# A change to a kernel

A Trainium2 kernel in Tile. Each change is traced through the code before it is run; then its result is given, and at the end why.

## The inputs

From the reference program:

~~~python
D_MODEL = 1024
BATCH = 1
SEQ = 2048
DEPTH = 1
D_MIX = 2 * D_MODEL
D_ATT = D_MIX // 2
ATT_HEAD_DIM = 64
ATT_HEADS = D_ATT // ATT_HEAD_DIM
ATT_STEPS = 128
DILATIONS = (1, 4, 16)
D_SSM = D_MIX - D_ATT
SSM_HEAD_DIM = 64
SSM_HEADS = D_SSM // SSM_HEAD_DIM
SSM_GROUPS = 2
SSM_STATE = 128
CONV_WIDTH = 4
CHUNK = 128
D_CONV = D_SSM + 2 * SSM_GROUPS * SSM_STATE
D_IN_PROJ = 4 * D_ATT + D_SSM + D_CONV + SSM_HEADS
SPLITS = (D_ATT, 2 * D_ATT, 3 * D_ATT, 4 * D_ATT, 4 * D_ATT + D_SSM, 4 * D_ATT + D_SSM + D_CONV)
NORM_EPS = 1e-5
kernel_name = 'hybrid_dilated_attn_ssd_block'
_drawn_inputs = setup_inputs
def setup_inputs(seed: int = 0) -> dict:
    key = jax.random.key(seed)
    ks = jax.random.split(key, 14)
    beta = (8.0 * DEPTH) ** -0.25
    f32 = jnp.float32
    x = jax.random.normal(ks[0], (BATCH, SEQ, D_MODEL), f32)
    col_scale = np.ones((D_IN_PROJ,), np.float32)
    col_scale[2 * D_ATT:3 * D_ATT] = beta
    col_scale[4 * D_ATT + D_SSM:4 * D_ATT + 2 * D_SSM] = beta
    w_in = jax.random.normal(ks[1], (DEPTH, D_MODEL, D_IN_PROJ), f32) * (D_MODEL ** -0.5) * jnp.asarray(col_scale)
    conv_w = jax.random.normal(ks[2], (DEPTH, CONV_WIDTH, D_CONV), f32) * (CONV_WIDTH ** -0.5)
    conv_b = 0.02 * jax.random.normal(ks[3], (DEPTH, D_CONV), f32)
    dt0 = jnp.exp(jax.random.uniform(ks[4], (DEPTH, SSM_HEADS), f32, math.log(1e-3), math.log(1e-1)))
    dt_bias = dt0 + jnp.log(-jnp.expm1(-dt0))
    a_log = jnp.log(jax.random.uniform(ks[5], (DEPTH, SSM_HEADS), f32, 1.0, 16.0))
    d_skip = 1.0 + 0.1 * jax.random.normal(ks[6], (DEPTH, SSM_HEADS), f32)
    att_norm_g = 1.0 + 0.1 * jax.random.normal(ks[7], (DEPTH, D_ATT), f32)
    ssm_norm_g = 1.0 + 0.1 * jax.random.normal(ks[8], (DEPTH, D_SSM), f32)
    w_out = jax.random.normal(ks[9], (DEPTH, D_MIX, D_MODEL), f32) * (D_MIX ** -0.5) * beta
    ln_g = 1.0 + 0.1 * jax.random.normal(ks[10], (DEPTH, D_MODEL), f32)
    ln_b = 0.02 * jax.random.normal(ks[11], (DEPTH, D_MODEL), f32)
    return {'x': x, 'w_in': w_in, 'conv_w': conv_w, 'conv_b': conv_b, 'dt_bias': dt_bias,
            'a_log': a_log, 'd_skip': d_skip, 'att_norm_g': att_norm_g, 'ssm_norm_g': ssm_norm_g,
            'w_out': w_out, 'ln_g': ln_g, 'ln_b': ln_b}
def setup_inputs(seed=0):
    import zlib
    import numpy as np
    out = dict(_drawn_inputs(seed))
    spreads = {}
    factors = {'conv_b': 3.806, 'ln_b': 2.849, 'd_skip': 2.683}
    for name, (base, spread) in spreads.items():
        noise = np.random.default_rng([zlib.crc32(name.encode()), seed]).standard_normal(out[name].shape)
        drawn = base * np.exp(spread * noise) if base else spread * noise
        out[name] = __import__('jax').numpy.asarray(drawn.astype(out[name].dtype))
    for name, factor in factors.items():
        out[name] = (out[name] * factor).astype(out[name].dtype)
    return out
~~~

## The kernel

This version passes the check below. Parts that the changes do not touch are left out, as marked.

~~~python
from contextlib import ExitStack
import numpy as np
import concourse.bass as bass
import concourse.tile as tile
from concourse import mybir
from concourse._compat import with_exitstack
F32 = mybir.dt.float32
F32R = mybir.dt.float32r
AF = mybir.ActivationFunctionType
OP = mybir.AluOpType
PSUM = bass.MemoryType.PSUM
DRAM = bass.MemoryType.DRAM
S = 2048
D = 1024
NR = 16
NJ = 128
BIG = 1.0e30
EPS = 1e-5
RR = [4 * (r % 4) + r // 4 for r in range(NR)]
OPTS = dict(schedule_with_timeline_sim=True)
ALPHA = float(np.float32(2.0 ** 0.25))
@with_exitstack
def hybrid_layer(ctx, tc, xT, xc, w52, wv, convw, convb, dtb, alog, dskp, gcol, wout,
                 lng, lnb, tabs, cst, out):
    nc = tc.nc
    def dap(t, off, ap):
        return bass.AP(tensor=t.tensor, offset=t.offset + off, ap=ap)
    ORDER = [*range(8, 16), *range(8)]
    consts = ctx.enter_context(tc.tile_pool(name="consts", bufs=1))
    dram = ctx.enter_context(tc.tile_pool(name="scr", bufs=1, space=DRAM))
    def dtile(name, shape):
        return dram.tile(shape, F32, name=name, tag=name)
    d_qh = [dtile(f"d_qh{i}", [128, S]) for i in range(8)]
    d_ql = [dtile(f"d_ql{i}", [128, S]) for i in range(8)]
    d_kh = [dtile(f"d_kh{i}", [128, S]) for i in range(8)]
    d_kl = [dtile(f"d_kl{i}", [128, S]) for i in range(8)]
    d_za = [dtile(f"d_za{i}", [128, S]) for i in range(8)]
    d_v = [dtile(f"d_v{d}", [16, 128, D]) for d in range(3)]
    d_wc = dtile("d_wc", [12, 7, 128, 1024])
    d_dt = dtile("d_dt", [128, 16, 16])
    d_xs = [dtile(f"d_xs{g}", [16, 128, 4, 128]) for g in range(2)]
    d_zs = [dtile(f"d_zs{g}", [16, 128, 2, 4, 64]) for g in range(2)]
    d_T = {(p, n): dtile(f"d_T{p}{n}", [2, 128, 4, 512]) for p in range(2)
           for n in ("B11", "B21", "B22", "T1", "T2", "T3", "T4")}
    d_cu = [dtile(f"d_cu{i}", [128, 2, 512]) for i in range(12)]
    d_bc = [dtile(f"d_bc{g}", [128, 16, 2, 128]) for g in range(2)]
# ... lines 47 to 55 stand in the diff
    ident = consts.tile([128, 128], F32, name="ident")
    one = consts.tile([128, 1], F32, name="one")
    nc.gpsimd.memset(one, 1.0)
    epst = consts.tile([128, 1], F32, name="epst")
    nc.gpsimd.memset(epst, EPS)
    gc = consts.tile([128, 16], F32, name="gc")
    gn = consts.tile([128, 16], F32, name="gn")
    def evac(i, o, a):
        if i % 2:
            nc.vector.tensor_copy(o, a)
        else:
            nc.scalar.copy(o, a)
    LEFT = ("B11", "T1", "B21", "T2", "B22", "T4", "T3")
    f2 = lambda a: a.rearrange("p r j -> p (r j)")
    c2 = ctx.enter_context(ExitStack())
    with ExitStack() as c1:
# ... lines 72 to 84 left out
        def sums_part(pool, k, r, c):
            b11, b12, b21, b22 = r[0][:, 0:512], r[0][:, 512:1024], r[1][:, 0:512], r[1][:, 512:1024]
            nm, o, a, b = (("T1", b11, b12, b11), ("T3", b12, b22, b12), ("T2", b22, b22, b11),
                           ("T4", b21, b22, b21))[c]
            nc.vector.tensor_tensor(o, a, b, op=OP.subtract)
            t = pool.tile([128, 2, 512], F32R, name="to", bufs=6)
# ... lines 91 to 131 stand in the diff
            nc.vector.scalar_tensor_tensor(t[:, 1], raw, g, t[:, 0].bitcast(F32), op0=OP.mult, op1=OP.subtract)
            nc.sync.dma_start(d_wo[e][:, :, hf * 512:hf * 512 + 512], t.bitcast(F32))
        with tc.tile_pool(name="ts", bufs=1, reuse_waits="tile") as ts, \
                tc.tile_pool(name="xp", bufs=1, reuse_waits="tile") as xp, \
                tc.tile_pool(name="vp", bufs=1, side="right", reuse_waits="tile") as vp:
            xh, xl = [[None, None] for k in range(8)], [[None, None] for k in range(8)]
# ... lines 138 to 143 left out
            def load_v(pc, k):
                c0, w = COLS[pc]
                vh, vl = [vp.tile([128, 272], F32R, name=f"v{p}{k}")[:, 0:w] for p in "hl"]
                raw = vp.tile([128, 272], F32, name="vraw", bufs=5)[:, 0:w]
                nc.sync.dma_start(raw, wv[:, k, c0:c0 + w])
                nc.scalar.copy(vh, raw)
                nc.gpsimd.tensor_tensor(vl, raw, vh.bitcast(F32), op=OP.subtract)
                vw[k] = (vh, vl)
            def v_mm(ps, pc, r, k):
                s = slice(r % 8 * NJ, r % 8 * NJ + NJ)
# ... lines 154 to 183 left out
            for pc in range(4):
# ... lines 185 to 196 left out
                if pc == 0:
# ... lines 198 to 202 left out
                    nc.sync.dma_start(gc, gcol)
                    nc.vector.tensor_scalar(gn, gc, -1.0, None, op0=OP.mult)
# ... lines 205 to 211 left out
                if pc > 1:
                    for e in range(4 * pc - 8, 4 * pc - 4):
                        raw = ts.tile([128, 1024], F32, name="st", bufs=4)
                        nc.sync.dma_start(raw, wout[e * 128:(e + 1) * 128])
                        for hf in range(2):
                            split_w(e, hf, raw[:, 512 * hf:512 * hf + 512],
                                    ts.tile([128, 2, 512], F32R, name="to", bufs=6))
            nc.sync.dma_start(d_dt.rearrange("j r h -> j (r h)"), dtj)
        wp = c1.enter_context(tc.tile_pool(name="wp", bufs=7, reuse_waits="tile"))
# ... lines 221 to 246 stand in the diff
                def f():
                    T.append([tp.tile([128, 4, 512], F32R, name=f"T{nm}{x}") for x in "hl"])
                    for a, t in enumerate(T[-1]):
                        nc.gpsimd.dma_start(t.rearrange("p k t -> p (k t)"),
                                            d_T[p, nm][a].rearrange("p k t -> p (k t)"))
# ... lines 252 to 269 stand in the diff
                q[nm] = wr.tile([128, 4, 128], F32, name="wr")
                queue.dma_start(q[nm], d_us[h][ct] if out else w52[ct][:, 4 * h:4 * h + 4, :])
            def first():
                q["S1"] = wr.tile([128, 4, 128], F32, name="wr")
                load("A11", ct0, 0)
            if part:
                return q, [lambda: load("A11", ct0, 0), lambda: load("A12", ct0, 1), lambda: load("A22", ct1, 1)]
            return q, [first, lambda: load("A12", ct0, 1), lambda: load("A22", ct1, 1), lambda: load("A21", ct1, 0)]
        SUMS = (1, 3, 4, 6)
        def column_side(q, save=None):
            W = []
            tt = lambda o, a, b, op=OP.subtract: nc.vector.tensor_tensor(q[o], q[a], q[b], op=op)
            def slot():
                W.append(wp.tile([128, 2, 4, 128], F32R, name="w"))
            def two(i, nm):
                t = W[i]
                nc.scalar.copy(t[:, 0], q[nm])
                nc.gpsimd.tensor_tensor(t[:, 1], q[nm], t[:, 0].bitcast(F32), op=OP.subtract)
                if save is not None and i in SUMS:
                    nc.sync.dma_start(d_wc[save, i], t.bitcast(F32).rearrange("p a k c -> p (a k c)"))
            def sums():
                tt("S1", "A21", "A22", OP.add)
                tt("A21", "A11", "A21")
            steps = [[], [slot, lambda: two(0, "A11")], [sums, slot, slot, lambda: two(2, "A12")],
                     [lambda: two(1, "S1")], [lambda: tt("A11", "S1", "A11")],
                     [lambda: tt("A12", "A12", "A11"), slot, lambda: two(3, "A11")],
                     [slot, lambda: two(4, "A12")], [slot, lambda: two(5, "A22")], [slot, lambda: two(6, "A21")]]
            return W, [lambda fs=fs: [f() for f in fs] for fs in steps]
        def column_reload(u, q):
            W = []
            def step(i):
                t = wp.tile([128, 2, 4, 128], F32R, name="w")
                if i in SUMS:
                    nc.gpsimd.dma_start(t.rearrange("p a k c -> p (a k c)"), d_wc[u, i])
                else:
                    nm = {0: "A11", 2: "A12", 5: "A22"}[i]
                    nc.scalar.copy(t[:, 0], q[nm])
                    nc.gpsimd.tensor_tensor(t[:, 1], q[nm], t[:, 0].bitcast(F32), op=OP.subtract)
                W.append(t)
            return W, [lambda: None] + [lambda i=i: step(i) for i in range(7)]
        later, count = {}, [0]
        def after(n, f):
            later.setdefault(count[0] + n, []).append(f)
# ... lines 313 to 316 left out
        def products(W, T, fin, to=None):
            def mm(ps, i, start=True):
                w, (th, tl) = W[i], T[i]
                for k in range(4):
                    nc.tensor.matmul(ps, w[:, 0, k], th[:, k], start=start and k == 0, stop=False,
                                     skip_group_check=not start)
                    nc.tensor.matmul(ps, w[:, 0, k], tl[:, k], start=False, stop=False,
                                     skip_group_check=not start)
                    nc.tensor.matmul(ps, w[:, 1, k], th[:, k], start=False, stop=(k == 3),
                                     skip_group_check=not start)
# ... lines 327 to 330 left out
            def put(ci, q, a, e, op=OP.add):
                if to:
                    v = lambda x: x.rearrange("p (s j) -> p s j", j=NJ)
                    nc.vector.tensor_tensor(to(ci, q), v(a), v(e), op=op)
                else:
                    nc.vector.tensor_tensor(e, a, e, op=op)
                after(1, lambda: fin(ci, q, e))
# ... lines 338 to 341 left out
            mm(pc, 1)
            p5 = keep(pc)
            flush()
            mm(pb, 2)
            put(0, 0, pb, p1)
            flush()
            mm(pa, 3, False)
            u2 = keep(pa)
            flush()
            mm(pc, 4, False)
            put(0, 1, pc, u2)
            flush()
            mm(pd, 5)
            p4 = keep(pd)
            flush()
            mm(pa, 6, False)
            put(1, 1, pa, p5)
            put(1, 0, pa, p4, OP.subtract)
            flush()
        def fin_z(p, i):
            def f(ci, q, e):
                nc.scalar.activation(e, e, AF.Silu)
                s = 512 * (2 * p + q)
                nc.sync.dma_start(d_za[i + ci][:, s:s + 512], e)
            return f
        def fin_qk(p, i, scale):
            dh, dl = (d_kh, d_kl) if scale == 1.0 else (d_qh, d_ql)
            def f(ci, q, e):
                hi = ev.tile([128, 512], F32R, name="ev")
                nc.scalar.activation(hi, e, AF.Copy, scale=scale)
                nc.vector.scalar_tensor_tensor(e, e, scale, hi.bitcast(F32), op0=OP.mult, op1=OP.subtract)
                s = slice(512 * (2 * p + q), 512 * (2 * p + q) + 512)
                nc.sync.dma_start(dh[i + ci][:, s], hi.bitcast(F32))
                nc.sync.dma_start(dl[i + ci][:, s], e)
            return f
        def fin_zs(p, i):
# ... lines 378 to 384 stand in the diff
                    nc.sync.dma_start(dap(d_zs[i // 4], 256 * p + (i % 4 + ci) * 64,
                                          [[512, 128], [128 * 512, 16], [1, 64]]),
                                      t[ci].rearrange("p n r j -> p n (r j)"))
            return f
        def fin_u(i):
            def f(ci, q, e):
                nc.sync.dma_start(d_cu[i + ci][:, q], e)
            return f
        def conv_tile(i, U):
            u = cp.tile([128, 19, NJ], F32, name="U", bufs=2)
            for tb in range(2):
                nc.gpsimd.dma_start(u[:, 3 + tb:19:4, :], d_cu[i][:, tb].rearrange("p (s j) -> p s j", j=NJ))
            nc.gpsimd.dma_start(u[:, 0, 1:NJ], d_cu[i][:, 1, 3 * NJ:4 * NJ - 1])
            nc.gpsimd.memset(u[:, 0:3, 0:1], 0.0)
            U.append(u)
        def conv_fin(i, U):
            def f(ci, q, e):
                nc.vector.tensor_copy(U[ci][:, 1 + q, 1:NJ], U[ci][:, 17 + q, 0:NJ - 1])
                if (ci, q) in ((1, 0), (0, 1)):
                    for n, g in enumerate(conv_steps(U[ci], i + ci)):
                        after((0, 1, 2, 3, 5)[n] + 4 * ci, g)
            return f
        def conv_steps(U, i):
            acc = []
            def first():
                acc.append(cp.tile([128, NR, NJ], F32, name="acc", bufs=1))
                nc.scalar.activation(acc[0], U[:, 0:16, :], AF.Copy, scale=cw[:, i, 0:1])
            def tap(j):
                return lambda: nc.vector.scalar_tensor_tensor(acc[0], U[:, j:j + 16, :], cw[:, i, j:j + 1], acc[0],
                                                              op0=OP.mult, op1=OP.add)
            def last():
                o = U[:, 0:16, :].rearrange("p s j -> p (s j)").rearrange("p (n r j) -> p n r j", r=NR, j=8)
# ... lines 417 to 485 left out
        def copy_v(d, b):
            o = (b % 4 * 512 + b // 4 * 32, 8 * b)[d - 1]
            nc.gpsimd.dma_start(d_v[d][b], dap(d_v[0], o * D, [[128 * D, (4, 16)[d - 1]], [D, (32, 8)[d - 1]], [1, D]]))
# ... lines 489 to 602 left out
        def fin_o(i):
            def f(ci, q, e):
                n = 2 * i + ci
                nc.scalar.activation(e, e, AF.Copy, scale=msq[:, n:n + 1])
                nc.vector.scalar_tensor_tensor(e, X[n, q], ALPHA, e, op0=OP.mult, op1=OP.add)
                nc.sync.dma_start(d_o[n][:, 512 * q:512 * q + 512], e)
                row_load(rows_.index((n, q)) + 2)
# ... lines 610 to 615 left out
        jobs = [(0, x) for x in one_ + conv[4:]]
        jobs += [(1, x) for x in one_ + [conv[4], rest[0], conv[5]] + rest[1:]]
        jobs += [(2, x) for x in rest]
        jobs += [(3, ("o", i)) for i in range(8)]
        base = {"c": 40, "s": 32, "q": 0, "k": 8, "z": 24}
        cts = [(base[k] + i, base[k] + i + 1) if k != "o" else (2 * i, 2 * i + 1) for _, (k, i) in jobs]
        T, steps = token_side(0)
# ... lines 623 to 629 left out
            f()
        for f in prep[4:]:
            f()
        q, steps_ = column_load(*cts[1])
        for f in steps_:
            f()
# ... lines 636 to 642 stand in the diff
            sd = sds.enter_context(tc.tile_pool(name="sd", bufs=1, side="right", reuse_waits="tile"))
            H = [sd.tile([128, 512], F32, name=f"H{g}") for g in range(2)]
            def load(i):
                SSD[i] = ssd_load(*units[i])
            for i, at in enumerate(spots):
                n0 = at - count[0]
                after(n0 - 3, lambda i=i: load(i))
                for d, f in ((0, ssd1), (1, ssd2), (1, ssd3), (3, ssd4), (4, ssd5), (5, ssd6), (6, ssd7), (8, ssd8)):
                    after(n0 + d, lambda i=i, f=f: f(SSD[i]))
            after(n0 + 9, out_plan)
        def out_plan():
            nonlocal qq, xp_
            sds.close()
            qk.append(c2.enter_context(tc.tile_pool(name="qk0", bufs=1, side="right", reuse_waits="tile")))
            qq = c2.enter_context(tc.tile_pool(name="qq", bufs=1, side="right", reuse_waits="tile"))
# ... lines 658 to 670 stand in the diff
        cps, sds = ExitStack(), ExitStack()
        cp = cps.enter_context(tc.tile_pool(name="cpa", bufs=1, side="right", reuse_waits="tile"))
        E = mybir.EngineType
        with tc.manual_schedule(engines={E.PE, E.DVE, E.Activation, E.Pool}):
            sub = ExitStack()
# ... lines 676 to 686 stand in the diff
                nT = T
                if m + 1 < len(jobs):
                    ph2 = jobs[m + 1][0]
                    if ph2 == 2 and ph2 == ph:
                        nW, prep = column_reload(m + 1 - 32, q)
                    else:
                        u = rest.index(jobs[m + 1][1]) if ph2 == 1 and jobs[m + 1][1] in rest[1:] else None
                        nW, prep = column_side(q, u)
                    for j, f in enumerate(prep):
# ... lines 696 to 703 stand in the diff
                        for j in range(7):
                            after(j, steps[j])
                if m + 2 < len(jobs):
                    o = jobs[m + 2][0] == 3
                    q2, steps_ = column_load(*cts[m + 2], nc.scalar, m + 2 > 32 and not o, o)
                    for n, f in zip((3, 4, 6, 7), steps_):
                        after(n, f)
                if 10 < m + 1 < len(jobs) and jobs[m + 1][1][0] == "c":
                    Un = [None]
                    after(6, lambda i=jobs[m + 1][1][1], U=Un: (U.clear(), conv_tile(i, U)))
                to = None
                if kind == "c" and p == 0:
                    fin = fin_u(i)
                elif kind == "c":
                    U, U2 = U2 or [], None
                    if not U:
                        after(0, lambda i=i, U=U: conv_tile(i, U))
                    after(4, lambda i=i, U=U: conv_tile(i + 1, U))
                    to = lambda ci, q, U=U: U[ci][:, 5 + q:19:4, :]
# ... lines 723 to 726 left out
                    fin = fin_o(i)
                elif kind == "z":
                    fin = fin_z(p, i)
                else:
                    fin = fin_qk(p, i, -0.125 if kind == "q" else 1.0)
# ... lines 732 to 745 stand in the diff
                    sub.close()
                    cps.close()
                    cp = cps.enter_context(tc.tile_pool(name="cpb", bufs=1, side="right", reuse_waits="tile"))
            while any(later.values()):
                flush()
    if True:
        qk.append(c2.enter_context(tc.tile_pool(name="qk1", bufs=1, side="right", reuse_waits="tile")))
        stp = c2.enter_context(tc.tile_pool(name="stp", bufs=2, side="right", reuse_waits="tile"))
        cm_ = c2.enter_context(tc.tile_pool(name="cm", bufs=1, side="right", reuse_waits="tile"))
        psN = c2.enter_context(tc.tile_pool(name="psN", bufs=2, space=PSUM, reuse_waits="tile"))
        io = c2.enter_context(tc.tile_pool(name="io", bufs=1, reuse_waits="tile"))
        psS = c2.enter_context(tc.tile_pool(name="psS", bufs=4, space=PSUM, reuse_waits="tile"))
        psT = c2.enter_context(tc.tile_pool(name="psT", bufs=2, space=PSUM, reuse_waits="tile"))
        f4 = lambda a: a.rearrange("p a b j -> p (a b j)")
        def load_pair(pr):
            A = pairs.setdefault(pr, dict(pr=pr, num=[], tab={}, v={}, q={0: []}, k=[]))
            A["st"] = stp.tile([128, 192], F32, name="st")
            return A
        def load_dil(A, d):
            pr = A["pr"]
            tb = A["tab"][d] = io.tile([128, 2, (128, 256, 256)[d]], F32, name=f"tb{d}", bufs=1)
# ... lines 767 to 795 left out
        def scores(A, d, qd, half):
            P = io.tile([128, 2, 2, 256], F32, name="P", bufs=3)
            tab = A["tab"][d]
# ... lines 799 to 836 left out
        def transposes(d, qd, half, P):
            pts = {}
            for which in (0, 1):
# ... lines 840 to 842 left out
                tp = psT.tile([128, 2, 2, 128], F32, name="T")
# ... lines 844 to 850 left out
        def values(A, d, qd, half, pts):
            if half == 0:
                if qd == 0:
                    A["num"].append(cm_.tile([128, NR, NJ], F32, name="num", bufs=6))
                A["N"] = psN.tile([128, 512], F32, name="N")
            nm, num, v = A["N"], A["num"][d], A["v"][d]
# ... lines 857 to 877 left out
        def statistics(A, part):
            pr, st, dst = A["pr"], A["st"], d_st[A["pr"]]
# ... lines 880 to 896 left out
        def weights(A, part):
            m_, s_ = A["cm"][:, :, 0], A["cm"][:, :, 1]
            if part == 0:
                mm = A["mm"] = cm_.tile([128, 32], F32, name="mm")
# ... lines 901 to 905 left out
            mm = A["mm"]
            nc.vector.tensor_tensor(s_, s_, m_, op=OP.mult)
            nc.vector.tensor_tensor(mm, s_[:, 0], s_[:, 1], op=OP.add)
            nc.vector.tensor_tensor(mm, mm, s_[:, 2], op=OP.add)
            nc.vector.reciprocal(mm, mm)
            nc.vector.tensor_tensor(m_, m_, mm[:, None, :].to_broadcast([128, 3, 32]), op=OP.mult)
            chain(A).dma_start(dap(d_wd[A["pr"]], 0, [[32, 128], [2 * S, 3], [1, 32]]), m_)
        def weight_load(A, d):
            wb = cm_.tile([128, NR, NJ], F32, name="wb", bufs=3)
            for h in range(2):
                chain(A).dma_start(f2(wb[64 * h:64 * h + 64]),
                                   dap(d_wd[A["pr"]], (d * 2 + h) * S, [[0, 64], [1, S]]))
            return wb
        def combine(A, d, wb=None):
# ... lines 920 to 923 left out
            pu = lambda a: a.rearrange("p (n r j) -> p r n j", r=NR, j=8)
            acc = A.get("acc")
            if d < 3:
                wb = wb or weight_load(A, d)
                eng.tensor_tensor(wb, A["num"][d], wb, op=OP.mult)
                if d == 2 and last:
                    for i in range(4):
                        u7.append(io.tile([128, 2, 2, 128], F32, name="PT", bufs=4).rearrange("p a b t -> p (a b) t"))
                        o7 = u7[i].rearrange("p n (r j) -> p r n j", j=8)
                        eng.tensor_tensor(o7, pv(wb)[:, :, 4 * i:4 * i + 4], pv(acc)[:, :, 4 * i:4 * i + 4],
                                          op=OP.add)
                    return
                if d:
                    eng.tensor_tensor(wb, wb, acc, op=OP.add)
                A["acc"] = wb
                return
            zt = cm_.tile([128, NR, NJ], F32, name="wb", bufs=3)
            nc.sync.dma_start(f2(zt), d_za[pr])
            u = f2(cm_.tile([128, NR, NJ], F32, name="wb", bufs=3))
# ... lines 943 to 953 stand in the diff
        W, SP, u7, free, os_ = {}, {}, [], [], []
        def big(name, dt=F32R):
            pool, n = ring[name]
            return f2(pool.tile([128, NR, NJ], dt, name=name.split("_")[0], bufs=n))
        def load_w(e, name):
            t = big(name)
            nc.gpsimd.dma_start(t, d_wo[e].rearrange("p a c -> p (a c)"))
            W[e] = t[:, 0:D], t[:, D:2 * D]
        def row():
            return f4(io.tile([128, 2, 2, 256], F32, name="P", bufs=3))
        def part(t, a):
            return t[:, a * D:a * D + D].rearrange("p (c t) -> p c t", t=128)
# ... lines 966 to 972 stand in the diff
        def split(n, last=True):
            u, t, c = raw[n], SP[n], slice(0, 8 if last else 7)
            if last:
                nc.vector.tensor_copy(u[:, 7, :], u7[n // 4][:, n % 4])
            nc.scalar.copy(part(t, 0)[:, c], u[:, c])
            nc.vector.tensor_tensor(part(t, 1)[:, c], u[:, c], part(t, 0)[:, c].bitcast(F32), op=OP.subtract)
        def squares(n):
# ... lines 980 to 982 left out
            nc.vector.tensor_reduce(sr[n // 4 % 2][:, n % 4], u.rearrange("p c t -> p t c"), axis=mybir.AxisListType.X, op=OP.add)
        def residual_load(n, queue=nc.sync):
            o = O[n] = os_[n // 2][:, n % 2 * D:n % 2 * D + D] if n < 4 else O.pop(n - 4)
            queue.dma_start(o, d_o[n])
        F = 4
        raw, parts = {}, []
        UT = ["num", "num", "qp"]
        banks = [("S", psS), ("S", psS), ("S", psS), ("S", psS), ("T", psT), ("T", psT)]
        def bank():
            name, pool = banks[0]
            banks.append(banks.pop(0))
            return pool.tile([128, 512], F32, name=name)
        def mm(ps, hf, lhs, es, first, last):
            s = slice(hf * 512, hf * 512 + 512)
            for e in es:
                wh, wl = [w[:, s] for w in W[e]]
                uh, ul = lhs(e)
                nc.tensor.matmul(ps, uh, wh, start=(first and e == es[0]), stop=False)
                nc.tensor.matmul(ps, uh, wl, start=False, stop=False)
                nc.tensor.matmul(ps, ul, wh, start=False, stop=(last and e == es[-1]))
        def mean_square(n):
            pn = psN.tile([128, 512], F32, name="N")
            nc.tensor.matmul(pn[:, 0:1], sr[n // 4 % 2][:, n % 4], one, start=True, stop=(n >= F))
            if n < F:
                nc.tensor.matmul(pn[:, 0:1], q7[:, n], one, start=False, stop=True)
            return pn
# ... lines 1009 to 1019 stand in the diff
            for hf in range(2):
                nc.scalar.copy(parts[n][:, hf * 512:hf * 512 + 512], pss[hf])
# ... lines 1022 to 1029 stand in the diff
            pss = []
            for hf in range(2):
                pss.append(bank())
                mm(pss[hf], hf, lambda e: (part(t, 0)[:, e, :], part(t, 1)[:, e, :]), range(8), True, True)
                if hf == 0:
                    pn = mean_square(n)
            free.append(t)
            return pss, pn
        def add(n, pss, pn):
            r = small[:, 8 * n:8 * n + 1]
            nc.scalar.activation(r, pn[:, 0:1], AF.Sqrt, bias=epst, scale=1.0 / D)
            if n < F:
                for hf in range(2):
                    s = slice(hf * 512, hf * 512 + 512)
                    nc.vector.tensor_tensor(parts[n][:, s], pss[hf], parts[n][:, s], op=OP.add)
                pss = [parts[n][:, 0:512], parts[n][:, 512:D]]
            nc.vector.reciprocal(r, r)
            o = O[n]
            for hf in range(2):
                s = slice(hf * 512, hf * 512 + 512)
                nc.vector.scalar_tensor_tensor(o[:, s], pss[hf], r, o[:, s], op0=OP.mult, op1=OP.add)
        def norm(n):
            o = O[n]
            stt = small[:, 128 + 12 * (n % 2):140 + 12 * (n % 2)].rearrange("p (h c) -> p h c", h=2)
            for hf in range(2):
                nc.vector.bn_stats(stt[:, hf], o[:, hf * 512:hf * 512 + 512])
            mv = small[:, 8 * n + 2:8 * n + 4]
            nc.vector.bn_aggr(mv, stt)
# ... lines 1058 to 1061 left out
            if n == 15:
                for s in (slice(0, 512), slice(512, D)):
                    nc.vector.scalar_tensor_tensor(o[:, s], o[:, s], mv[:, 0:1], lg[:, s], op0=OP.subtract,
                                                   op1=OP.mult)
# ... lines 1066 to 1068 left out
            nm = small[:, 8 * n + 5:8 * n + 6]
# ... lines 1070 to 1074 left out
        def gate(d, eng):
            num = f2(pairs[7]["num"][d])
            eng.tensor_tensor(num, num, zt7, op=OP.mult)
# ... lines 1078 to 1082 left out
        with tc.manual_schedule(engines={E.PE, E.DVE, E.Activation, E.Pool}):
            for i in range(len(todo) + TA + 1):
                if i < len(todo):
                    pr, d, qd, half = todo[i]
                    if i == 0:
                        load_pair(0)
                        for k in range(3):
                            load_dil(pairs[0], k)
                        permute(pairs[0], 1)
                    if (d, qd, half) == (0, 0, 0):
                        permute(pairs[pr], 2)
                    if (d, qd, half) == (2, 0, 0) and pr < 7:
                        permute(pairs[pr + 1], 1)
                    pts[i] = scores(pairs[pr], d, qd, half)
# ... lines 1097 to 1099 left out
                if i > TA:
                    pr, d, qd, half = todo[i - TA - 1]
                    values(pairs[pr], d, qd, half, pts.pop(i - TA - 1))
                    if (d, qd, half) == (1, 3, 1):
                        statistics(pairs[pr], 0)
                    if (d, qd, half) == (2, 3, 1):
                        statistics(pairs[pr], 1)
                        gather(pairs[pr])
                    at = d, qd, half
                    if pr and at[:2] == (0, 2 if pr == 7 else 3):
# ... lines 1110 to 1116 stand in the diff
                        if at == (0, 3, 1):
                            pairs[pr + 1] = load_pair(pr + 1)
                        if at == (1, 0, 0):
                            load_qk(pairs[pr + 1])
                        if (qd, half) == (3, 1) and d < 2:
                            load_dil(pairs[pr + 1], d)
                    elif at == (0, 0, 1):
                        for e, name in enumerate(("kh_0", "kl_0")):
                            load_w(e, name)
                    elif at == (1, 0, 0):
                        for e, name in enumerate(("qh", "ql", "v"), 2):
                            load_w(e, name)
                        zt7 = big("num", F32)
                        nc.gpsimd.dma_start(zt7, d_za[7])
                    elif at == (1, 3, 0):
# ... lines 1132 to 1135 left out
                    elif at == (1, 3, 1):
                        load_w(7, "v")
                    elif at == (2, 0, 0):
                        fetch_parts(1)
                        fetch_early(1)
                    elif at == (2, 1, 0):
                        gate(0, nc.gpsimd)
                    if pr and at == (0, 3, 1):
                        load_dil(pairs[pr], 2)
            A = pairs[7]
# ... lines 1146 to 1178 left out
            e7 = big("wb").rearrange("p (a n t) -> p a n t", n=4, t=128)
# ... lines 1180 to 1240 left out
    A = {}
# ... lines 1242 to 1259 left out
def kernel(**inputs):
# ... lines 1261 to 1264 left out
    args = [nc.dram_tensor(n, a.shape, mybir.dt.from_np(a.dtype), kind="ExternalInput").ap()
            for n, a in arrays.items()]
    args.append(nc.dram_tensor("out_0_dram", (S, D), F32, kind="ExternalOutput").ap())
# ... lines 1268 to 1272 left out
~~~

## The check

Each version is built for the chip and then run in the instruction-level simulator with its race detector on. The run must end, and the outputs must be finite and agree with the reference within bounds. A version can fail by a data race, a semaphore race, a deadlock, NaN or inf, wrong values, a read of memory that it has not written, or a refusal by the build. The simulator fills memory that was never written with NaN and refuses most reads of bytes that still belong to an earlier tile. Tile gives a tile its slot at its first write; tiles of one tag take their slots in the order in which the code first writes them, while other ready work may be reordered; a deadlock over slots is found when the kernel is built.

## Change 1, to the kernel above

~~~diff
--- before.py
+++ after.py
@@ -47,9 +47,9 @@
     d_cs = dtile("d_cs", [256, 128])
     d_us = [dtile(f"d_us{g}", [16, 128, 4, 128]) for g in range(2)]
     d_wo = dtile("d_wo", [8, 128, 2, D])
-    d_U = {n: dtile(f"d_U{n}", [2, 128, 4, 512]) for n in ("B11", "B21", "B22", "T1", "T2", "T3", "T4")}
+    d_U = {n: dtile(f"d_U{n}", [128, 4, 512]) for n in ("B11", "B21", "B22", "T1", "T2", "T3", "T4")}
     d_o = dtile("d_o", [16, 128, D])
-    d_uh = dtile("d_uh", [3, 128, 2, 7, 128])
+    d_uh = dtile("d_uh", [3, 128, 2, 6, 128])
     d_ua = dtile("d_ua", [16, 128, 7, 128])
     d_st = [dtile(f"d_st{i}", [3, 4, S]) for i in range(8)]
     d_wd = [dtile(f"d_wd{i}", [3, 2, S]) for i in range(8)]
@@ -91,41 +91,28 @@
             nc.scalar.copy(t[:, 0], o)
             nc.vector.tensor_tensor(t[:, 1], o, t[:, 0].bitcast(F32), op=OP.subtract)
             nc.sync.dma_start(dap(d_T[0, nm], k * 512, [[2048, 128], [128 * 2048, 2], [1, 512]]), t.bitcast(F32))
-        def in_steps(c, dst, k, name, o, bufs, queue, make=None, gain=None):
-            put = lambda n, f: later.setdefault(n, []).append(f)
-            t = []
-            def high():
-                t.append(sums.tile([128, 2, 512], F32R, name=name, bufs=bufs))
-                if gain is None:
-                    nc.scalar.copy(t[0][:, 0], o())
-                else:
-                    nc.scalar.activation(t[0][:, 0], o(), AF.Copy, scale=gain)
-            def low():
-                h = t[0][:, 0].bitcast(F32)
-                if gain is None:
-                    nc.vector.tensor_tensor(t[0][:, 1], o(), h, op=OP.subtract)
-                else:
-                    nc.vector.scalar_tensor_tensor(t[0][:, 1], o(), gain, h, op0=OP.mult, op1=OP.subtract)
-            def store():
-                queue.dma_start(dap(dst, k * 512, [[2048, 128], [128 * 2048, 2], [1, 512]]), t[0].bitcast(F32))
-            if make:
-                put(c, make)
-            put(c + 1, high)
-            put(c + 2, low)
-            put(c + 3, store)
+        put = lambda n, f: later.setdefault(n, []).append(f)
         def token_sums(k, b):
             R = {}
-            put = lambda n, f: later.setdefault(n, []).append(f)
             def load(nm, h, q):
                 R[nm] = sums.tile([128, 512], F32, name="st", bufs=5)
                 kk = k + 4 * h
                 nc.sync.dma_start(R[nm], xT[kk * 128:(kk + 1) * 128, 1024 + 512 * q:1536 + 512 * q])
-            for n, x in ((-7, ("11", 0, 0)), (-5, ("12", 0, 1)), (-4, ("22", 1, 1)), (-3, ("21", 1, 0))):
+            for n, x in ((-7, ("11", 0, 0)), (-3, ("12", 0, 1)), (-2, ("22", 1, 1)), (0, ("21", 1, 0))):
                 put(max(b + n, 0), lambda x=x: load(*x))
             for c, (nm, o, a, d) in enumerate((("T1", "11", "12", "11"), ("T3", "12", "22", "12"),
                                                ("T2", "22", "22", "11"), ("T4", "21", "22", "21"))):
-                in_steps(b + c, d_T[1, nm], k, "to", lambda o=o: R[o], 3, nc.sync,
-                         lambda o=o, a=a, d=d: nc.vector.tensor_tensor(R[o], R[a], R[d], op=OP.subtract))
+                t = []
+                def high(o=o, t=t):
+                    t.append(sums.tile([128, 2, 512], F32R, name="to", bufs=2))
+                    nc.scalar.copy(t[0][:, 0], R[o])
+                def low(o=o, t=t, nm=nm):
+                    nc.vector.tensor_tensor(t[0][:, 1], R[o], t[0][:, 0].bitcast(F32), op=OP.subtract)
+                    nc.sync.dma_start(dap(d_T[1, nm], k * 512, [[2048, 128], [128 * 2048, 2], [1, 512]]),
+                                      t[0].bitcast(F32))
+                put(b + 2 * c, lambda o=o, a=a, d=d: nc.vector.tensor_tensor(R[o], R[a], R[d], op=OP.subtract))
+                put(b + 2 * c + 1, high)
+                put(b + 2 * c + 2, low)
         def split_w(e, hf, raw, t):
             g = gc[:, e:e + 1]
             nc.scalar.activation(t[:, 0], raw, AF.Copy, scale=g)
@@ -221,26 +208,32 @@
         wr = c1.enter_context(tc.tile_pool(name="wr", bufs=7, reuse_waits="tile"))
         tp = c1.enter_context(tc.tile_pool(name="tp", bufs=1, reuse_waits="tile"))
         ev = c1.enter_context(tc.tile_pool(name="ev", bufs=6, reuse_waits="tile"))
-        def output_side(k, at, at_load):
+        def output_side(k, b, at_load):
             R = {}
             col = lambda a, h: a[:, 8 + k + 4 * h:9 + k + 4 * h]
+            def tile_(nm):
+                R[nm] = sums.tile([128, 512], F32, name="wo", bufs=13)
+                return R[nm]
             def load():
                 for nm, h, c in (("11", 0, 0), ("22", 1, 1), ("21", 1, 0), ("12", 0, 1)):
-                    R[nm] = sums.tile([128, 512], F32, name="woraw", bufs=8)
                     e = 8 + k + 4 * h
-                    nc.sync.dma_start(R[nm], wout[e * 128:e * 128 + 128, c * 512:c * 512 + 512])
-            later.setdefault(at_load, []).append(load)
-            stt = nc.vector.scalar_tensor_tensor
-            for c, (nm, o, make, gain) in enumerate((
-                    ("B11", "11", None, col(gc, 0)),
-                    ("B22", "22", lambda: nc.scalar.activation(R["22"], R["22"], AF.Copy, scale=col(gc, 1)), None),
-                    ("B21", "21", None, col(gc, 1)),
-                    ("T1", "11", lambda: nc.vector.tensor_tensor(R["11"], R["12"], R["11"], op=OP.subtract),
-                     col(gc, 0)),
-                    ("T3", "12", lambda: stt(R["12"], R["12"], col(gn, 0), R["22"], op0=OP.mult, op1=OP.add), None),
-                    ("T2", "22", lambda: stt(R["22"], R["11"], col(gn, 0), R["22"], op0=OP.mult, op1=OP.add), None),
-                    ("T4", "21", lambda: stt(R["21"], R["21"], col(gn, 1), R["22"], op0=OP.mult, op1=OP.add), None))):
-                in_steps(at(c), d_U[nm], k, "wot", lambda o=o: R[o], 4, nc.gpsimd, make, gain)
+                    nc.sync.dma_start(tile_(nm), wout[e * 128:e * 128 + 128, c * 512:c * 512 + 512])
+            def item(nm, make):
+                def f():
+                    make(tile_(nm))
+                    nc.sync.dma_start(d_U[nm][:, k], R[nm])
+                return f
+            act, stt, tt = nc.scalar.activation, nc.vector.scalar_tensor_tensor, nc.vector.tensor_tensor
+            put(at_load, load)
+            for n, nm, make in (
+                    (0, "B11", lambda o: act(o, R["11"], AF.Copy, scale=col(gc, 0))),
+                    (0, "B22", lambda o: act(o, R["22"], AF.Copy, scale=col(gc, 1))),
+                    (1, "B21", lambda o: act(o, R["21"], AF.Copy, scale=col(gc, 1))),
+                    (2, "T1", lambda o: stt(o, R["12"], col(gc, 0), R["B11"], op0=OP.mult, op1=OP.subtract)),
+                    (3, "T3", lambda o: stt(o, R["12"], col(gn, 0), R["B22"], op0=OP.mult, op1=OP.add)),
+                    (3, "T2", lambda o: tt(o, R["B22"], R["T1"], op=OP.subtract)),
+                    (4, "T4", lambda o: tt(o, R["T2"], R["B21"], op=OP.subtract))):
+                put(b + n, item(nm, make))
         def token_side(p):
             T = []
             def step(nm):
@@ -252,18 +245,25 @@
                 return f
             return T, [step(nm) for nm in LEFT]
         def output_load():
-            T = []
-            def step(i):
-                nm = LEFT[i]
-                if i < 2:
-                    pool = (qk[0], qq)[i]
-                    T.append([pool.tile([128, NR, NJ], F32R, name="kq"[i] + x).rearrange(
-                        "p (k r) j -> p k (r j)", k=4) for x in "hl"])
+            T, stage = [None] * 7, {}
+            def load(i):
+                stage[i] = qq.tile([128, NR, NJ], F32, name="q" + "hl"[i % 2], bufs=1).rearrange(
+                    "p (k r) j -> p k (r j)", k=4)
+                nc.scalar.dma_start(stage[i].rearrange("p k t -> p (k t)"), d_U[LEFT[i]].rearrange("p k t -> p (k t)"))
+            def high(i):
+                if i:
+                    T[i] = [tp.tile([128, 4, 512], F32R, name=f"T{LEFT[i - 1]}{x}") for x in "hl"]
                 else:
-                    T.append([tp.tile([128, 4, 512], F32R, name=f"T{LEFT[i - 2]}{x}") for x in "hl"])
-                for a, t in enumerate(T[-1]):
-                    nc.gpsimd.dma_start(t.rearrange("p k t -> p (k t)"), d_U[nm][a].rearrange("p k t -> p (k t)"))
-            return T, [lambda i=i: step(i) for i in range(7)]
+                    T[i] = [qk[0].tile([128, NR, NJ], F32R, name="k" + x).rearrange("p (k r) j -> p k (r j)", k=4)
+                            for x in "hl"]
+                for h in range(2):
+                    nc.scalar.copy(T[i][0][:, 2 * h:2 * h + 2], stage[i][:, 2 * h:2 * h + 2])
+            def low(i):
+                for h in range(2):
+                    s = slice(2 * h, 2 * h + 2)
+                    (nc.gpsimd if i in (2, 5) else nc.vector).tensor_tensor(
+                        T[i][1][:, s], stage[i][:, s], T[i][0][:, s].bitcast(F32), op=OP.subtract)
+            return T, load, high, low
         def column_load(ct0, ct1, queue=nc.gpsimd, part=False, out=False):
             q = {}
             def load(nm, ct, h):
@@ -378,7 +378,7 @@
             t = {}
             def f(ci, q, e):
                 if ci not in t:
-                    t[ci] = cp.tile([128, 16, 8, 8], F32, name="ez", bufs=1)
+                    t[ci] = cp.tile([128, 16, 8, 8], F32, name="ez", bufs=2)
                 nc.scalar.activation(t[ci][:, :, 4 * q:4 * q + 4].rearrange("p n r j -> p r n j"),
                                      e.rearrange("p (r n j) -> p r n j", r=4, j=8), AF.Silu)
                 if q != ci:
@@ -636,7 +636,7 @@
         units = [(n, g) for n in range(16) for g in range(2)]
         spots = [7 * 23 + 4 * i for i in range(32)]
         SSD, sd, H, qk, qq, xp_, q2, U2, Un = {}, None, None, [], None, None, None, None, None
-        oT, osteps = output_load()
+        oT, o_load, o_high, o_low = output_load()
         def ssd_plan():
             nonlocal sd, H
             cps.close()
@@ -658,13 +658,22 @@
             xp_ = c1.enter_context(tc.tile_pool(name="xr", bufs=1, side="right", reuse_waits="tile"))
             row_load(0)
             row_load(1)
-            osteps[0]()
-            osteps[1]()
-        pairs = {}
-        def load_qk(A):
+            n0 = 7 * 43
+            for i in range(7):
+                c = n0 + 3 * i // 2 if i else n0 - 4
+                put(c, lambda i=i: o_high(i))
+                put(c + 1, lambda i=i: o_low(i))
+                if i < 5:
+                    put(c + 1, lambda i=i: o_load(i + 2))
+            o_load(0)
+            o_load(1)
+        pairs = {0: dict(pr=0, num=[], tab={}, v={}, q={0: []}, k=[])}
+        def load_qk(A, only=None):
             pr = A["pr"]
             for x, src, to in (("qh", d_qh, A["q"][0]), ("kh", d_kh, A["k"]),
                                ("ql", d_ql, A["q"][0]), ("kl", d_kl, A["k"])):
+                if only not in (None, "qk".index(x[0])):
+                    continue
                 t = (qq if x[0] == "q" else qk[pr % 2]).tile([128, NR, NJ], F32R, name=x, bufs=1)
                 nc.gpsimd.dma_start(f2(t), src[pr])
                 to.append(t)
@@ -676,11 +685,8 @@
             dps = decays(sub.enter_context(tc.tile_pool(name="dtp", bufs=1, side="right", reuse_waits="tile")))
             next(dps)
             for k in range(4):
-                token_sums(k, 7 + 7 * k)
-                at = lambda c, k=k: 37 + (7 * k + c) * 30 // 28
-                output_side(k, at, 35 if k < 2 else 37 + (7 * k - 1) * 30 // 28 - 4)
-            for j in range(32):
-                later.setdefault(4 * j + (3 if j < 13 else 25), []).append(lambda j=j: copy_v(1 + j // 16, j % 16))
+                token_sums(k, 7 + 8 * k)
+                output_side(k, (45, 50, 58, 63)[k], (42, 42, 55, 55)[k])
             sums = sub.enter_context(tc.tile_pool(name="sums", bufs=1, side="right", reuse_waits="tile"))
             for m, (ph, (kind, i)) in enumerate(jobs):
                 p = ph % 2
@@ -696,8 +702,6 @@
                         after(j, f)
                     if ph2 == 3 and ph2 != ph:
                         nT = oT
-                        for j in range(5):
-                            after(j, osteps[j + 2])
                         after(0, rms)
                     elif ph2 != ph:
                         nT, steps = token_side(ph2 % 2)
@@ -732,14 +736,15 @@
                 if m == 22:
                     after(3, ssd_plan)
                 if m + 1 == len(jobs):
-                    pairs[0] = dict(pr=0, num=[], tab={}, v={}, q={0: []}, k=[])
-                    after(1, lambda: load_qk(pairs[0]))
+                    later[count[0]].insert(0, lambda: load_qk(pairs[0], 1))
+                if m + 2 == len(jobs):
+                    after(0, lambda: load_qk(pairs[0], 0))
                 U2, Un = Un, None
                 products(W, T, fin, to)
                 W, T, q = nW, nT, q2
                 if m in (1, 2, 3):
                     next(dps, None)
-                if m == 4:
+                if m == 5:
                     sub.close()
                     sums = sub.enter_context(tc.tile_pool(name="wo", bufs=1, side="right", reuse_waits="tile"))
                 if m == 9:
@@ -943,11 +948,11 @@
             eng.tensor_tensor(pu(u), pv(acc), pv(zt), op=OP.mult)
             nc.sync.dma_start(dap(d_ua, pr * 128, [[7 * 128, 128], [128 * 7 * 128, 16], [1, 128]]),
                               u.rearrange("p (n t) -> p n t", t=128))
-            t, u = cm_.tile([128, 2, 3, 128], F32R, name="uh", bufs=1), u.rearrange("p (n t) -> p n t", t=128)[:, 0:3]
+            t, u = A["uh"], u = cm_.tile([128, 2, 3, 128], F32R, name="uh", bufs=1), u.rearrange("p (n t) -> p n t", t=128)[:, 0:3]
             eng.tensor_copy(t[:, 0], u)
             eng.tensor_tensor(t[:, 1], u, t[:, 0].bitcast(F32), op=OP.subtract)
-            for a in range(2):
-                nc.sync.dma_start(dap(d_uh, (a * 7 + pr) * 128, [[14 * 128, 128], [128 * 14 * 128, 3], [1, 128]]),
+            for a in range(2 if pr < 6 else 0):
+                nc.sync.dma_start(dap(d_uh, (a * 6 + pr) * 128, [[12 * 128, 128], [128 * 12 * 128, 3], [1, 128]]),
                                   t[:, a].bitcast(F32))
         ring = {"qh": (qq, 1), "ql": (qq, 1), "qp": (io, 4), "v": (io, 3), "num": (cm_, 6), "wb": (cm_, 3)}
         ring.update({f"k{p}_{i}": (qk[i], 1) for p in "hl" for i in range(2)})
@@ -966,7 +971,7 @@
         def fetch_parts(n):
             SP[n] = free.pop(0) if len(free) else big(UT.pop(0))
         def fetch_early(n):
-            nc.gpsimd.dma_start(SP[n].rearrange("p (a c t) -> p a c t", a=2, t=128)[:, :, 0:7], d_uh[n])
+            nc.gpsimd.dma_start(SP[n].rearrange("p (a c t) -> p a c t", a=2, t=128)[:, :, 0:6], d_uh[n])
         def fetch_raw(n, queue=nc.sync):
             u = raw[n] = row().rearrange("p (c t) -> p c t", t=128)
             queue.dma_start(u[:, 0:7], d_ua[n])
@@ -1009,11 +1014,9 @@
         def product_early(n):
             t = SP.pop(n)
             pss = [bank(), bank()]
-            lhs = lambda e: (part(t, 0)[:, e, :], part(t, 1)[:, e, :])
             for hf in range(2):
-                mm(pss[hf], hf, lhs, range(6), True, False)
-            for hf in range(2):
-                mm(pss[hf], hf, lhs, [6], False, True)
+                mm(pss[hf], hf, lambda e: (part(t, 0)[:, e, :], part(t, 1)[:, e, :]), range(7 if n == 3 else 6),
+                   True, True)
             free.append(t)
             return pss
         def keep_early(n, pss):
@@ -1022,8 +1025,10 @@
         def product_last(n):
             pn = mean_square(n)
             pss = [bank(), bank()]
+            two = pairs[6]["uh"], e7
             for hf in range(2):
-                mm(pss[hf], hf, lambda e: (e7[:, 0, n], e7[:, 1, n]), [7], True, True)
+                mm(pss[hf], hf, lambda e: (two[e - 6][:, 0, n], two[e - 6][:, 1, n]), [7] if n == 3 else [6, 7],
+                   True, True)
             return pss, pn
         def product(n):
             t = SP.pop(n)
@@ -1110,7 +1115,7 @@
                         weights(pairs[pr - 1], half)
                     step = ((1, 0, 0), (1, 1, 0), (1, 3, 0), (2, 2, 0))
                     if pr == 7:
-                        step = ((0, 3, 0), (1, 0, 0), (1, 1, 0), (1, 2, 0))
+                        step = ((1, 0, 1), (1, 1, 0), (1, 2, 0), (1, 3, 1))
                     if pr and at in step:
                         combine(pairs[pr - 1], step.index(at))
                     if pr < 7:
~~~

### Trace

1. The diff, hunk by hunk.
   - DRAM: `d_U` loses its high/low axis, and `d_uh` goes from 7 to 6 columns.
   - `in_steps` goes. `token_sums` is retimed, with "st" bufs=5 and "to" bufs=2.
   - `output_side` stores unsplit values through "wo" bufs=13.
   - `output_load` becomes load/high/low over "qh"/"ql" stages, "kh"/"kl" and the `tp` tags.
   - "ez" goes to bufs=2.
   - `out_plan` queues these steps, and `load_qk` gets `only`.
   - The job prologue changes the calls, and its `copy_v` loop of 32 entries is removed.
   - The job loop drops `osteps`, moves the `load_qk` calls and closes `sub` at m==5.
   - `combine` keeps `A["uh"]`. `fetch_early`, `product_early` and `product_last` shift column 6. Pair 7's `step` times move.

2. Flush numbering. `after(0, f)` must run at the next flush, so a flush runs the entries at the current count and then advances. `products` has seven flushes, so job m covers 7m to 7m+6. The old close at m==4 with its first load at 35 agrees.

3. `token_sums`, b = 7, 15, 23, 31. Does a fifth "st" slot come free in time?
   - Each new tile takes a free slot of the tag. The next "11" loads at b+1 over the previous k's "21", whose last `low` was at b.
   - The next "12" at b+5 replaces "12", last read by T3's `low` at b+4. "22" at b+6 replaces "11", last read by the T2 subtraction at b+4. "21" at b+8 replaces "22", last read at b+6, when T4 is formed.
   - The last `low` is at 31+8 = 39, before the m==5 close at 42.
   - T1=12-11, T3=22-12, T2=22-T1 and T4=T2-21 match `sums_part`. This closes.

4. `output_side`, loads at 42, 42, 55, 55 and items at 45, 50, 58, 63. Can 13 slots hold it?
   - Tiles 0-7 are the loads of k=0,1; 8-14 are k=0's items, 15-21 k=1's. Tile 13 (T2) takes R["11"] of k=0, whose reader B11 came earlier; tile 14 takes "22".
   - When tiles 15-18 come, "21" and "12" of k=0, then "11" and "22" of k=1, are each already read. At tile 20 (T2), "12" of k=1 has been read by T3 just before. The last, 43, comes after the last read of tile 30, B11 of k=2.
   - The last item is at 67, before the m==9 close at 70.
   - T1=g*R12-B11, T3=B22-g*R12, T2=B22-T1 and T4=T2-B21 are the old values. This closes.

5. Where does phase 3 begin?
   - `column_reload(m + 1 - 32, q)` puts phase 2 at job 32. `rest` has 12 entries, as `d_wc` has, so phase 3 starts at job 44, count 308. `n0 = 7 * 43` is one job earlier.
   - `out_plan` runs at 161+124+9 = 294. `o_high(0)` is at 297 and `o_low(0)` at 298, followed there by `o_load(2)`.
   - For i=1 they are at 302/303, for i=3 at 305/306, for i=6 at 310/311. Product i of job 44 is emitted after flush 307+i, so every `T[i]` exists in time.

6. Does `high(i)` overwrite a phase-2 operand too soon? It writes tag `T{LEFT[i - 1]}`. Job 43's product i-1 is emitted before flush 300+i, and 301+3i//2 is not earlier. The stage slots alternate, and `load(i + 2)` follows `low(i)` in the same list. From `load(2)` on, the stage loads in ACT's FIFO wait on DVE or Pool work that depends on an earlier ACT copy, so these waits close no cycle. The Pool subtractions take SBUF operands only.

7. `load_qk`: `only=0` takes "qh"/"ql" at job 50, after `low(6)` at 311. For K, `later[count[0]].insert(0, ...)` needs an existing key at 357. The previous job's final `put` calls `after(1, ...)` at count 356, so it exists by then. Product 0 reads "kh"/"kl" ahead of that flush (six flushes are printed; the seventh is in the left-out lines). `pairs[0]` now exists from the start, and `setdefault` keeps it.

8. The tail.
   - `t, u = A["uh"], u = ...` is a chained assignment; both targets get the same pair of values.
   - The `d_uh` strides 12*128 and 128*12*128 fit [3,128,2,6,128]. For n<3 the early product sums e=0..5 and the last one 6 and 7; for n==3 it is 0..6, then 7. Each e is counted once.
   - The new pair-7 combine times still follow `weights` at (0,2), and "num" slots of pair 6 are read before the "num" requests at (2,0,0). "ez" adds 4 KiB, while "sums" falls from 22 to 18 KiB and "wo" from 32 to 26 KiB, so no space step is needed while either is open.

9. The removed loop. The old line was `copy_v(1 + j // 16, j % 16)` for j in 0..31.
   - j=0 wrote `d_v[1][0]`, j=15 `d_v[1][15]`, j=16 `d_v[2][0]` and j=31 `d_v[2][15]`, each by a DMA from `d_v[0]`. These are all 16 blocks of both dilated layouts.
   - Does any new line fill them? No added line names `d_v` or `copy_v`. The definition stays and no printed caller is left.
   - `d_v` is declared as three separate tiles, and `copy_v` is the only printed writer of indices 1 and 2.

10. Are they read? `load_pair` makes `v={}` per pair, `load_dil(A, d)` runs for d = 0, 1, 2, and `values` takes `v = A["v"][d]`. The line in `load_dil` that names the DRAM source is left out, as is the V evacuation. The printed structure (one V operand per dilation, one `d_v` tensor per dilation, a copy that builds the strided layouts) points to `d_v[1]` and `d_v[2]` as the sources. The diff does not touch that loader, so it has not been redirected to `d_v[0]`. The suspicion stays open only on those hidden lines.

11. Weighing. Slots, timing, algebra and Python binding of the rest close. The one fault is the lost producer of `d_v[1]` and `d_v[2]`: the first dilation-1 or dilation-2 V load would read DRAM tiles that nothing wrote. This is certain on any schedule if the loader uses them. NaN in the outputs would be only a later sign of it. The forecast is a read of unwritten memory, with some room for a hidden writer or source.

Verdict before the run: it reads memory that it has not written, or goes out of bounds (chance of passing: 21 in 100).

### Result

The version produced NaN or inf.

~~~text
NonfiniteError: d_v1_101 has 262144 nan elements, 100%
~~~

## Trying a fix

Step 9 found it: the removed 32-entry loop held the only printed calls of `copy_v`. The message's `d_v1` is `d_v[1]`; its 262144 NaN elements equal 16 × 128 × 128, likely one pair's column slice. Restoring the loop also fills `d_v[2]`, which shares the slip.

~~~diff
--- before.py
+++ after.py
@@ -688,4 +688,6 @@
                 token_sums(k, 7 + 8 * k)
                 output_side(k, (45, 50, 58, 63)[k], (42, 42, 55, 55)[k])
+            for j in range(32):
+                put(4 * j + (3 if j < 13 else 25), lambda j=j: copy_v(1 + j // 16, j % 16))
             sums = sub.enter_context(tc.tile_pool(name="sums", bufs=1, side="right", reuse_waits="tile"))
             for m, (ph, (kind, i)) in enumerate(jobs):
~~~

All 16 blocks of both dilated layouts are written again, at counts 3 to 51 and 77 to 149, long before attention reads them. The copies go from DRAM to DRAM and take no SBUF slot, so the space totals stand. The remaining risk is a fault that the NaN hid, in the retimed output side or in the kept `uh` tile; the trace's arithmetic for both holds, so a pass is likely. Chance of passing: 87 in 100.

The patched version passed the check.

The run confirms that restoring the 32 calls clears the NaN; the patched version was not run on a chip. The patch cures the fault: the blocks have a writer again. It gives up one part of the change, the removal of the copies, and keeps the rest. Later counts, before the first attention loads, would also serve. That the 262144 elements are one pair's column slice is a guess at left-out lines. No run tested the other hunks one by one.

## Why change 1 failed

A scratch tile needs a producer before its first read. The rule comes from the code, with the NaN fill from the check's description. Before the change the queued calls of `copy_v` supplied that producer for both dilated layouts. The result on a chip would be harmed too (not run): dilation 1, and dilation 2 if its loads read the other copy, would use whatever bytes the DRAM holds as V.

The trace in hindsight. Step 9 decided it. Step 10 left open whether the hidden loader reads the two copies; the message settles it for `d_v[1]`. For `d_v[2]` the source remains inferred, since the run stopped earlier. The report came as NaN in `d_v1` itself, before any output.

Steps 5 and 7 rested partly on left-out flush lines. The patched version keeps the rescheduling those steps examined and passes, so it shows no further fault there.

To carry over. When a change reschedules queued work and deletes a loop of deferred calls, list each DRAM tile those calls wrote, and check that some remaining call still fills every block before its reader.
